# A change to a kernel

A Trainium2 kernel in raw Bass. Each change is traced through the code before it is run; then its result is given, and at the end why.

## The inputs

From the reference program:

~~~python
D_MODEL = 1024
BATCH = 1
SEQ = 512
DEPTH = 1
DEC_BATCH = 8
DEC_SEQ = 1
PAST_LEN = 2048
PAGE_SIZE = 128
MIX_WIDTH = D_MODEL
HEAD_DIM = 64
ATTN_WIDTH = MIX_WIDTH // 2
N_Q_HEADS = ATTN_WIDTH // HEAD_DIM
N_KV_HEADS = 2
GQA_GROUP = N_Q_HEADS // N_KV_HEADS
KV_WIDTH = N_KV_HEADS * HEAD_DIM
WINDOW = 128
GM_WIDTH = MIX_WIDTH - ATTN_WIDTH
GM_GROUPS = 4
GM_DIM = GM_WIDTH // GM_GROUPS
CHUNK = 128
D_FF = 2816
PLE_DIM = 256
IN_COLS = ATTN_WIDTH + 2 * KV_WIDTH + 2 * GM_WIDTH
SPLITS = (ATTN_WIDTH, ATTN_WIDTH + KV_WIDTH, ATTN_WIDTH + 2 * KV_WIDTH,
          ATTN_WIDTH + 2 * KV_WIDTH + GM_WIDTH)
RMS_EPS = 1e-6
LN_EPS = 1e-5
ATTN_SCALE = HEAD_DIM ** -0.5
kernel_name = "hymba_swa_sink_gmlp_macaron_step"
_drawn_inputs = setup_inputs
def setup_inputs(seed: int = 0) -> dict:
    key = jax.random.key(seed)
    ks = iter(jax.random.split(key, 40))
    f32 = jnp.float32
    L, D, F = DEPTH, D_MODEL, D_FF
    def nrm(shape, scale):
        return jax.random.normal(next(ks), shape, f32) * scale
    def gain(shape):
        return 1.0 + nrm(shape, 0.05)
    return {
        "x_prompt": nrm((BATCH, SEQ, D), 1.0),
        "x_sample": nrm((DEC_BATCH, DEC_SEQ, D), 1.0),
        "cache_k_win": nrm((L, DEC_BATCH, WINDOW, N_KV_HEADS, HEAD_DIM), 1.0),
        "cache_v_win": nrm((L, DEC_BATCH, WINDOW, N_KV_HEADS, HEAD_DIM), 1.0),
        "p_prompt": nrm((L, BATCH, SEQ, PLE_DIM), 1.0),
        "p_sample": nrm((L, DEC_BATCH, DEC_SEQ, PLE_DIM), 1.0),
        "g_ffn1": gain((L, D)),
        "w1_ffn1": nrm((L, D, F), D ** -0.5),
        "w3_ffn1": nrm((L, D, F), D ** -0.5),
        "w2_ffn1": nrm((L, F, D), F ** -0.5),
        "g_mix": gain((L, D)),
        "w_in": nrm((L, D, IN_COLS), D ** -0.5),
        "b_in": nrm((L, IN_COLS), 0.02),
        "attn_sinks": nrm((L, N_Q_HEADS), 0.5),
        "gm_ln_g": gain((L, GM_WIDTH)),
        "gm_ln_b": nrm((L, GM_WIDTH), 0.02),
        "gm_w_s": nrm((L, GM_GROUPS, CHUNK, CHUNK), CHUNK ** -0.5),
        "gm_b_s": 1.0 + nrm((L, GM_GROUPS, CHUNK), 0.1),
        "w_out": nrm((L, MIX_WIDTH, D), MIX_WIDTH ** -0.5),
        "b_out": nrm((L, D), 0.02),
        "g_ffn2": gain((L, D)),
        "w1_ffn2": nrm((L, D, F), D ** -0.5),
        "w3_ffn2": nrm((L, D, F), D ** -0.5),
        "w2_ffn2": nrm((L, F, D), F ** -0.5),
        "g_ple": gain((L, D)),
        "w_ple_gate": nrm((L, D, D), D ** -0.5),
        "w_ple_proj": nrm((L, PLE_DIM, D), PLE_DIM ** -0.5),
        "g_final": gain((D,)),
    }
def setup_inputs(seed=0):
    import zlib
    import numpy as np
    out = dict(_drawn_inputs(seed))
    spreads = {}
    factors = {'attn_sinks': 8.0, 'gm_ln_b': 2.855, 'b_out': 3.337, 'g_ffn2': 3.458, 'g_ple': 169.957}
    for name, (base, spread) in spreads.items():
        noise = np.random.default_rng([zlib.crc32(name.encode()), seed]).standard_normal(out[name].shape)
        drawn = base * np.exp(spread * noise) if base else spread * noise
        out[name] = __import__('jax').numpy.asarray(drawn.astype(out[name].dtype))
    for name, factor in factors.items():
        out[name] = (out[name] * factor).astype(out[name].dtype)
    return out
~~~

## The kernel

This version passes the check below. Parts that the changes do not touch are left out, as marked.

~~~python
import collections
from contextlib import ExitStack
import concourse.bass as bass
from concourse import mybir
F32 = mybir.dt.float32
F32R = mybir.dt.float32r
I32 = mybir.dt.int32
ALU = mybir.AluOpType
ACT = mybir.ActivationFunctionType
AX_X = mybir.AxisListType.X
P = 128
D, FF, PLE = 1024, 2816, 256
TP, TS = 512, 8
T = TP + TS
HALF = T // 2
NB = TP // P
KD, KF, KP = D // P, FF // P, PLE // P
HD, NQ, NKV, GQ = 64, 8, 2, 4
# ... lines 19 to 32 left out
LAST_HALVES = tuple((m, h) for h in range(2) for m in range(N_WHOLE, KD))
ITEM_UNIT = (3, 4, 5, 6, 7, 8, 9, 10)
C_BOUT, C_Q, C_K, C_V, C_U, C_G, C_FIN, C_LNG, C_LNB, N_COLS = 32, 40, 44, 45, 46, 50, 54, 62, 66, 70
# ... lines 36 to 43 stand in the diff
X_DIRECT = (0, 1, 4, 5, 6, 7)
X_BY_DVE = (2, 3)
X_BY_ACT = (0, 1, 7, 4, 5, 6)
XO_ORDER = (B11, T1, T2, B21, B22, T3, T4)
# ... lines 48 to 56 stand in the diff
UNITS = ()
for pair_ in range(2, KF // 2):
# ... lines 59 to 67 stand in the diff
N_STD = 8
N_UNIT = len(UNITS)
N_ADDED = KD // 2 * len(DN_CHUNKS)
UNIT_STEPS = ("w_sum13", "w_hi_a", "w_sum24", "w_hi_13", "w_neg_12", "w_lo_a", "w_hi_24", "w_lo_13", "w_hi_22", "w_lo_24",
# ... lines 72 to 79 stand in the diff
    def prep(i):
        kind, *arg = loads[i]
        if kind == "unit":
            return [(name, arg[0]) for name in UNIT_STEPS]
        return [("w", "up", n) for n in arg[0]]
# ... lines 85 to 96 left out
    def put(n, place, *what):
        at[(n, place)] = at.get((n, place), []) + list(what)
# ... lines 99 to 106 left out
    for n, (kind, p, i) in enumerate(UNITS):
# ... lines 108 to 112 left out
        else:
# ... lines 114 to 116 left out
            else:
                put(n + 2, "b", ("h_lo", p))
                put(n + 2, "c", ("hs_lo", p))
    def finish(n):
        kind, p, i = UNITS[n]
        if kind == "dn":
# ... lines 123 to 129 stand in the diff
                steps += side[n]
# ... lines 131 to 141 stand in the diff
                steps.append(("comb", n - 1))
            steps += at.get((n, "a"), []) + q[0]
            steps += [("prod", n, 5), ("seed", n)] + q[1] + at.get((n, "b"), [])
            if behind:
                steps.append(("prod", n - 1, 4))
            steps += [("snap", n, 5)] + q[2] + at.get((n, "c"), []) + [("prod", n, 6)]
            if behind:
                steps += finish(n - 1)
            steps += at.get((n, "d"), []) + q[3] + [("prod", n, 2), ("snap", n, 6)] + at.get((n, "e"), []) + q[4]
            if is_dn:
                steps.append(("dn_b", n))
            steps.append(("prod", n, 3))
# ... lines 154 to 167 stand in the diff
        return [("in", u) for u in range(N_IN)]
    return [("gate", 0), ("proj", 0), ("proj", 1)] + [("gate", m) for m in range(1, KD)]
def weight_plan(steps):
    done, count = {}, 0
    for s in range(2):
        for kind, *arg in steps:
# ... lines 174 to 183 left out
        for key in (last_keys(0) + [("out", m) for m in range(KD)] if s == 0 else last_keys(1)):
# ... lines 185 to 187 left out
    cell, slot, free, raw, index = {}, {}, {}, {}, {}
    def tile(key, s_, parts=1):
# ... lines 190 to 195 left out
        index[key] = len(index)
    for s in range(2):
# ... lines 198 to 228 left out
        if s == 0:
            n = 0
            for key in last_keys(0) + [("out", m) for m in range(KD)]:
                q = key[0] == "in" and IN_ORDER[key[1]][0] == "q"
                tile(key, MIX_SLOTS[n % 4], NKV if q else 3 if key[0] == "out" else 1)
                n += 1
        else:
            for n, key in enumerate(last_keys(1)):
                tile(key, LAST_SLOTS[n % 6])
# ... lines 238 to 244 stand in the diff
        (3, 5): [("kv_turn",)],
        (7, 7): [("ws_sum",)],
# ... lines 247 to 270 left out
    def put(u, k, *stages):
        extra[(u, k)] = list(stages) + extra.get((u, k), [])
# ... lines 273 to 286 left out
    steps = []
# ... lines 288 to 297 left out
def hybrid_decoder_layer(nc, a, o):
    steps = mixer_steps()
    ffn = ffn_steps()
    done, cell, slot, free, raw, index = weight_plan(ffn)
    with ExitStack() as ctx:
        def sb(name, shape, dt=F32, scope=ctx):
            return scope.enter_context(nc.sbuf_tensor(name, shape, dt))
        def skip(scope, nbytes, name):
            sb(name, [P, nbytes // 4], scope=scope)
        def sem(name):
            return ctx.enter_context(nc.semaphore(name))
# ... lines 309 to 316 left out
        sq = sb("sq", [P, T])
        diag = sb("diag", [P, T])
        with ExitStack() as under:
            snap = sb("snap", [P, 2, Q], scope=under)
        ssq = sb("ssq", [P, T])
# ... lines 322 to 330 left out
        with ExitStack() as s:
            wh = sb("w_hi", [P, 14, 512], F32R, s)
            with ExitStack() as under:
                w_raw = sb("w_raw", [P, 14, 512], scope=under)
            wl = sb("w_lo", [P, 14, 512], F32R, s)
# ... lines 336 to 404 left out
        with ExitStack() as s:
            skip(s, W_END + 2 * KD * T * 4, "skip_last")
            p_rows = sb("p_rows", [P, NB, PLE], scope=s)
            ps_rows = sb("ps_rows", [P, PLE], scope=s)
# ... lines 409 to 416 left out
        ps = ctx.enter_context(nc.psum_tensor("ps", [P, 8, 512], F32))
        raw_in = [sem(f"raw_in{i}") for i in range(10)]
        w_hi_ready, w_lo_ready = sem("w_hi_ready"), sem("w_lo_ready")
        unit_done = sem("unit_done")
# ... lines 421 to 423 left out
        p_in, ps_in = sem("p_in"), sem("ps_in")
# ... lines 425 to 428 left out
        x_ready = sem("x_ready")
        xg_hi_ready, xg_lo_ready = sem("xg_hi_ready"), sem("xg_lo_ready")
        p_turned, p_ready = sem("p_turned"), sem("p_ready")
        sq_made = sem("sq_made")
        sq_added = sem("sq_added")
# ... lines 434 to 441 left out
        lo12_in = [sem(f"lo12_in{i}") for i in range(2)]
# ... lines 443 to 448 stand in the diff
        mix_in = sem("mix_in")
# ... lines 450 to 490 left out
        def halves(ap):
            return ap.rearrange("p (h t) -> p h t", h=2)
        def col(c):
            return cols[:, c:c + 1]
        def w_at(t, key):
            c = cell[key]
            return t[:, c:c + 2, :].rearrange("p a c -> p (a c)")
# ... lines 498 to 528 left out
        def banks(first, step):
            return ps[:, first:first + step + 1:step, 0:HALF]
        last_index = {key: i for i, key in enumerate(key for key in index if key[0] == "last")}
        summed = [("up", 0, n) for n in range(4, N_STD)] + [("up", 1, n) for n in range(3, N_STD)]
        first_out = [("in", u) for u in range(8, N_IN)] + [("out", m) for m in range(3)]
# ... lines 534 to 540 stand in the diff
                                                  and key not in next_first)}
        def lo_wait(eng, key):
            if key in by_pool:
                eng.wait_ge(w_lo_ready, by_pool[key] + 1)
            elif key in last_index:
# ... lines 546 to 551 stand in the diff
                eng.wait_ge(gate_lo, late_gates.index(key) + 1)
            else:
                i = summed.index(key)
                eng.wait_ge(lo_in[i % 2], 16 * (i // 2 + 1))
        def std_key(s, arg):
            kind, *rest = arg
            if kind == "next":
                return last_keys(s)[rest[0]]
            return (kind, s, *rest)
# ... lines 561 to 569 left out
        def _(sp_):
            def slot_free(key):
                if free[key]:
                    sp_.wait_ge(unit_done, free[key])
            def load(key, src):
# ... lines 575 to 577 left out
                sp_.dma_start(dst, src).then_inc(raw_in[slot[key]], 16)
            def load_unit(s, n):
                g = N_UNIT * s + n
                kn = k_tiles(n)
                if g >= 2:
                    sp_.wait_ge(w_summed, 4 * (g - 2) + 2)
                    sp_.wait_ge(unit_hi, 4 * (g - 1))
# ... lines 585 to 613 left out
            for h, landed in enumerate((x_in, x_in_right)):
                for b in range(NB):
                    part = slice(h * 512, (h + 1) * 512)
# ... lines 617 to 621 left out
            for name in ("g_mix", "g_ffn2", "g_ple", "b_out"):
                sp_.dma_start(rows[r0:r0 + 8, :], a[name][0].rearrange("(k p) -> k p", p=P)).then_inc(rows_in, 16)
# ... lines 624 to 628 left out
            sp_.dma_start(rows[C_K:C_FIN, :], b_in[512:1792].rearrange("(k p) -> k p", p=P)).then_inc(rows_in, 16)
            sp_.dma_start(rows[C_FIN:C_LNG, :], a["g_final"].rearrange("(k p) -> k p", p=P)).then_inc(rows_in, 16)
            for r0, name in ((C_LNG, "gm_ln_g"), (C_LNB, "gm_ln_b")):
                sp_.dma_start(rows[r0:r0 + GG, :], a[name][0].rearrange("(k p) -> k p", p=P)).then_inc(rows_in, 16)
            load_ffn(0, 2)
            offset = {"q": 0, "k": 512, "v": 640, "u": 768, "g": 1280}
            for u, name in enumerate(IN_ORDER):
                key = ("in", u)
                c0 = offset[name[0]] + (int(name[1]) * P if name[0] in "ug" else 0)
                if name[0] == "q":
                    j = int(name[1])
                    slot_free(key)
                    for c in range(NKV):
                        src = w_dram["w_in"][:, :, c * 256 + j * HD:c * 256 + (j + 1) * HD]
                        dst = w_at(w_raw, key).rearrange("p (k c d) -> p k c d", k=KD, c=NKV)[:, :, c, :]
                        sp_.dma_start(dst, src).then_inc(raw_in[slot[key]], 16)
# ... lines 645 to 647 left out
            for m in range(KD):
# ... lines 649 to 651 left out
                for c in range(NKV):
                    sp_.dma_start(dst[c * HD:(c + 1) * HD, 0:4, :],
                                  wo[c * 256:(c + 1) * 256, m * P:(m + 1) * P].rearrange("(j d) c -> d j c", d=HD)
                                  ).then_inc(raw_in[slot[key]], 16)
                sp_.dma_start(dst[:, 4:8, :], wo[512:1024, m * P:(m + 1) * P].rearrange("(j d) c -> d j c", d=P)
                              ).then_inc(raw_in[slot[key]], 16)
# ... lines 658 to 664 stand in the diff
                m = key[1]
                if key[0] == "gate":
# ... lines 667 to 669 left out
            for b in (2, 3):
                sp_.wait_ge(y_ready[b], 2)
                sp_.dma_start(o["y_prompt"][0, b * P:(b + 1) * P, :], y[:, b, :]).then_inc(out_done, 16)
            sp_.wait_ge(y_ready[NB], 2)
            sp_.dma_start(o["y_sample"].rearrange("b t d -> (b t) d"), y[0:TS, NB, :]).then_inc(out_done, 16)
            sp_.wait_ge(y_ready[0], 2)
            sp_.dma_start(o["y_prompt"][0, 0:P, :], y[:, 0, :]).then_inc(out_done, 16)
            sp_.wait_ge(out_done, 16 * 13)
        @block.scalar
        def _(act):
            def split_hi(key):
                act.wait_ge(raw_in[slot[key]], raw[key])
                nc.scalar.activation(w_at(wh, key), w_at(w_raw, key), ACT.Copy).then_inc(w_hi_ready, 1)
                if key in summed:
                    act.wait_ge(w_hi_ready, index[key] + 1)
                    nc.scalar.activation(w_at(wl, key), w_at(wh, key).bitcast(F32), ACT.Copy,
                                         scale=-1.0).then_inc(w_negated, 1)
            def x_hi(stat, m):
# ... lines 688 to 695 stand in the diff
                nc.scalar.activation(rstd[:, TP:T], ps[:, 7, 8:8 + TS], ACT.Copy).then_inc(rstd_ready, 1)
            def ffn_stage(s):
                for kind, *arg in ffn:
                    if kind in ("w", "hi"):
                        split_hi(std_key(s, arg))
# ... lines 701 to 710 left out
                    elif kind == "xo_hi":
# ... lines 712 to 715 left out
                        else:
                            act.wait_ge(xo_summed, 4 * s + 1 + (T1, T3, T2, T4).index(op))
# ... lines 718 to 726 left out
                    elif kind == "w_hi_13":
                        j, = arg
                        act.wait_ge(w_summed, 4 * (N_UNIT * s + j) + 2)
# ... lines 730 to 743 left out
                    elif kind == "w_hi_22":
# ... lines 745 to 749 left out
                        nc.scalar.activation(w_cells(wh, s, j, "a22"), w_second(s, j, 1), ACT.Copy).then_inc(unit_hi, 1)
# ... lines 751 to 753 left out
                    elif kind == "seed":
                        j, = arg
                        b = 3 * (j % 2)
                        act.wait_ge(unit_done, done[("prod", s, j, 1)])
                        nc.scalar.activation(ps[:, b + 1, 0:Q], ps[:, b, 0:Q], ACT.Copy).then_inc(seeded, 1)
                    elif kind == "snap":
# ... lines 760 to 762 left out
                        act.wait_ge(unit_done, done[("prod", s, j, r)])
                        if g:
                            act.wait_ge(combined, g)
                        nc.scalar.activation(snap[:, 0 if r == 5 else 1, :], ps[:, b + 2 if r == 5 else b, 0:Q], ACT.Copy,
                                             scale=1.0 if UNITS[j][0] == "up" else 0.5).then_inc(snapped, 1)
                    elif kind == "silu":
# ... lines 769 to 772 left out
                        act.wait_ge(combined, g + 1)
                        nc.scalar.activation(t4[:, 2:4, :], t4[:, 2:4, :], ACT.Silu)
                        act.wait_ge(unit_done, done[("prod", s, j, 4)])
                        act.wait_ge(h_ready, 13 * s + 4 + p - 2)
                        nc.scalar.activation(t4[:, 0:2, :], ps[:, b:b + 2, 0:Q], ACT.Silu).then_inc(silu_ready, 1)
                    elif kind == "h_hi":
# ... lines 779 to 781 left out
                        act.wait_ge(unit_done, slot_read(s, p))
                        nc.scalar.activation(flat(hop_hi[:, H_SLOT[p], 0:n, :]), flat(hop[:, H_SLOT[p], 0:n, :]),
                                             ACT.Copy).then_inc(h_hi_ready, 1)
                    elif kind == "hs_hi":
                        p, = arg
                        act.wait_ge(h_summed, 3 * (len(DN_PAIRS) * s + p + 1))
# ... lines 788 to 795 stand in the diff
            act.dma_start(rows[0:KD, :], a["g_ffn1"][0].rearrange("(k p) -> k p", p=P)).then_inc(gain_in, 16)
            act.dma_start(xs_rows[0:TS, :], a["x_sample"].rearrange("b t d -> (b t) d")).then_inc(x_in[NB], 16)
# ... lines 798 to 800 left out
            nc.scalar.activation(sq_rows[0:TS, 1, :], xs_rows[0:TS, :], ACT.Square,
# ... lines 802 to 811 left out
            def first_hi(m):
# ... lines 813 to 815 left out
                else:
                    act.wait_ge(x_by_dve, X_BY_DVE.index(m) + 2)
# ... lines 818 to 856 left out
            for kind, *arg in steps:
# ... lines 858 to 891 left out
                elif kind == "g_turn":
                    g, bank = arg[0], 4
# ... lines 894 to 930 left out
                elif kind == "o_take":
                    i = arg[0]
                    part = slice(256 * (i % 2), 256 * (i % 2) + 256)
                    act.wait_ge(o_made, i + 1)
                    nc.scalar.activation(mix_hi[:, i // 2, part], ps[:, 7, part], ACT.Copy).then_inc(o_hi, 1)
# ... lines 936 to 952 left out
                elif kind == "s_take":
                    act.wait_ge(s_out, 1)
                    for c in range(NKV):
                        part = slice(c * HD, (c + 1) * HD)
                        nc.scalar.activation(mix_hi[part, 0:4, TP:T],
                                             s_o[part, :, c * GQ:(c + 1) * GQ].rearrange("p s j -> p j s"),
                                             ACT.Copy).then_inc(s_hi, 1)
# ... lines 960 to 965 stand in the diff
                split_hi(key)
            spread(3)
            for m in range(N_WHOLE):
                if m:
                    for key in last_keys(1)[5 + m:6 + m]:
# ... lines 971 to 974 left out
                act.wait_ge(sq_added, 28 + m)
                act.wait_ge(x_ready, 24 + m + 1)
                nc.scalar.activation(sq[:], x[:, m, :], ACT.Square).then_inc(sq_made, 1)
# ... lines 978 to 980 left out
            for i, (m, h) in enumerate(LAST_HALVES):
# ... lines 982 to 989 left out
                act.wait_ge(sq_added, 28 + N_WHOLE + (0, 1, 2, 0, 3, 4)[i])
                act.wait_ge(x_ready, 24 + N_WHOLE + i + 1)
                nc.scalar.activation(sq[:, t], x[:, m, t], ACT.Square).then_inc(sq_made, 1)
# ... lines 993 to 1007 left out
        def _(pool):
            def split_lo(key):
# ... lines 1010 to 1021 left out
                pool.wait_ge(w_hi_ready, index[key] + 1)
                nc.gpsimd.tensor_tensor(w_at(wl, key), w_at(w_raw, key), w_at(wh, key).bitcast(F32),
                                        ALU.subtract).then_inc(w_lo_ready, 1)
            def clear_ssq(stat):
# ... lines 1026 to 1038 stand in the diff
                        g = N_UNIT * s + j
                        pool.wait_ge(a2_negated, 2 * g + 1)
                        if g > 1:
                            pool.wait_ge(lo12_in[g % 2], 16 * (g // 2))
                        pool.dma_start(w_cells(wl, s, j, "a12").rearrange("p o (k c) -> p (o k) c", k=k_tiles(j)),
                                       w_part(s, j, 1, 0), accum_op=ALU.add).then_inc(lo12_in[g % 2], 16)
                    elif kind == "w_lo_22":
                        j, = arg
                        g = N_UNIT * s + j
                        pool.wait_ge(a2_negated, 2 * g + 2)
                        if g > 1:
# ... lines 1050 to 1060 stand in the diff
            pool.wait_ge(consts_ready, 3)
            nc.gpsimd.affine_select(out=ident[:], in_=ident[:], compare_op=ALU.not_equal, fill=1.0, base=0,
# ... lines 1063 to 1065 left out
            pool.wait_ge(unit_done, done[("down", 0, KD - 1)])
# ... lines 1067 to 1106 left out
        def _(dve):
# ... lines 1108 to 1112 left out
            def rsqrt(stat=None):
                link(nc.vector.tensor_scalar(rs_i[:], var[:].bitcast(I32), 1, None, ALU.logical_shift_right))
                link(nc.vector.tensor_scalar(rs[:].bitcast(I32), rs_i[:], -1.0, RSQRT_SEED, ALU.mult, ALU.add))
                for i in range(3):
# ... lines 1117 to 1119 left out
                    step = nc.vector.scalar_tensor_tensor(out=rs[:], in0=rs_t[:], scalar=1.5, in1=rs[:], op0=ALU.add,
                                                          op1=ALU.mult)
                    if i == 2 and stat is not None:
                        step.then_inc(root_ready, 1)
                    else:
                        link(step)
            def stat_rsqrt(stat):
                if stat:
                    dve.wait_ge(stat_summed, stat)
# ... lines 1129 to 1138 left out
            def x_lo(stat, m):
                dve.wait_ge(xg_hi_ready, 8 * stat + m + 1)
                nc.vector.scalar_tensor_tensor(out=xg[stat][1][:, m, :], in0=x[:, m, :], scalar=col(8 * stat + m),
                                               in1=xg[stat][0][:, m, :].bitcast(F32),
                                               op0=ALU.mult, op1=ALU.subtract).then_inc(xg_lo_ready, 1)
# ... lines 1144 to 1146 left out
            def ffn_stage(s):
                if s:
                    dve.wait_ge(out_done, 16 * 8)
                for kind, *arg in ffn:
                    if kind == "lo" and arg[0] == "last":
                        key = std_key(s, arg)
# ... lines 1153 to 1158 stand in the diff
                        if f == 0:
                            dve.wait_ge(rstd_ready, 2 * (2 * s + 1))
                        else:
                            dve.wait_ge(silu_ready, 13 * s + f)
                        dve.wait_ge(unit_done, done[("up", s, 2 * f)])
                        nc.vector.tensor_tensor(halves(ta), pair(STD_PAIR[2 * f]), halves(rstd[:]),
                                                ALU.mult).then_inc(a_ready, 1)
                    elif kind == "swi_b":
# ... lines 1167 to 1170 left out
                        dve.wait_ge(unit_done, done[("up", s, 2 * f + 1)])
# ... lines 1172 to 1178 left out
                    elif kind == "xn":
# ... lines 1180 to 1188 left out
                        else:
                            nc.vector.scalar_tensor_tensor(
                                out=xo_raw[:, B21:B22 + 1:B22 - B21, m - 4, :], in0=halves(x[:, m, :]),
                                scalar=g_col, in1=halves(rstd[:]), op0=ALU.mult, op1=ALU.mult).then_inc(xn_made, 1)
# ... lines 1193 to 1299 left out
                    elif kind == "h":
# ... lines 1301 to 1305 left out
                        dve.wait_ge(combined, g + 1)
                        right = hop[:, H_SLOT[p], slice(*h_rows(p)), :]
                        nc.vector.tensor_tensor(right, right, t4[:, 2:4, :], ALU.mult)
                        dve.wait_ge(unit_done, done[("prod", s, j, 4)])
                        nc.vector.tensor_tensor(hop[:, H_SLOT[p], B21:B11 + 1, :], t4[:, 0:2, :], ps[:, b:b + 2, 0:Q],
                                                ALU.mult).then_inc(h_ready, 1)
                    elif kind == "h_sum":
# ... lines 1313 to 1316 left out
                        nc.vector.tensor_tensor(h[:, T1:T3 + 1, :], h[:, T4:T4 + 1, :].broadcast_to([P, 2, Q]),
                                                h[:, B11:B22 + 1, :], ALU.subtract).then_inc(h_summed, 1)
                        dve.wait_ge(h_summed, before + 1)
                        nc.vector.tensor_tensor(h[:, T2, :], h[:, B22, :], h[:, T1, :], ALU.subtract).then_inc(h_summed, 1)
                        dve.wait_ge(h_summed, before + 2)
                        nc.vector.tensor_tensor(h[:, T4, :], h[:, B21, :], h[:, T2, :], ALU.subtract).then_inc(h_summed, 1)
                    elif kind == "h_lo":
# ... lines 1324 to 1328 left out
                        nc.vector.tensor_tensor(flat(hop_lo[:, H_SLOT[p], 0:n, :]), flat(hop[:, H_SLOT[p], 0:n, :]),
                                                flat(hop_hi[:, H_SLOT[p], 0:n, :]).bitcast(F32),
                                                ALU.subtract).then_inc(h_lo_ready, 1)
                    elif kind == "hs_lo":
                        p, = arg
                        dve.wait_ge(hs_hi_ready, len(DN_PAIRS) * s + p + 1)
                        nc.vector.tensor_tensor(flat(hop_lo[:, H_SLOT[p], 3:7, :]), flat(hop[:, H_SLOT[p], 3:7, :]),
                                                flat(hop_hi[:, H_SLOT[p], 3:7, :]).bitcast(F32),
                                                ALU.subtract).then_inc(hs_lo_ready, 1)
# ... lines 1338 to 1352 stand in the diff
                        nc.vector.tensor_tensor(p_lo[:], p_t[:], p_hi[:].bitcast(F32), ALU.subtract).then_inc(pple_lo, 1)
# ... lines 1354 to 1356 left out
            def first_x_lo(m):
# ... lines 1358 to 1362 left out
                nc.vector.scalar_tensor_tensor(out=h_lo[:, m, 0:TP], in0=src, scalar=col(m),
                                               in1=h_hi[:, m, 0:TP].bitcast(F32), op0=ALU.mult,
                                               op1=ALU.subtract).then_inc(xg_lo_ready, 1)
# ... lines 1366 to 1371 left out
            def first_lo(n):
                key = first_up[n]
                dve.wait_ge(w_hi_ready, index[key] + 1)
                nc.vector.tensor_tensor(w_at(wl, key), w_at(w_raw, key), w_at(wh, key).bitcast(F32),
                                        ALU.subtract).then_inc(up_lo, 1)
# ... lines 1377 to 1414 left out
            for kind, *arg in steps:
# ... lines 1416 to 1484 left out
                elif kind == "o_take":
                    i = arg[0]
                    part = slice(256 * (i % 2), 256 * (i % 2) + 256)
# ... lines 1488 to 1547 left out
                elif kind == "s_build":
# ... lines 1549 to 1553 left out
                    for c in range(NKV):
                        part = slice(c * HD, (c + 1) * HD)
# ... lines 1556 to 1589 left out
                elif kind == "s_lo":
                    for c in range(NKV):
                        part = slice(c * HD, (c + 1) * HD)
# ... lines 1593 to 1646 left out
            def last_root(part, i):
# ... lines 1648 to 1651 left out
                step = nc.vector.scalar_tensor_tensor(out=rs[:, c], in0=rs_t[:, c], scalar=1.5, in1=rs[:, c], op0=ALU.add,
# ... lines 1653 to 1694 left out
        def _(pe):
# ... lines 1696 to 1704 left out
            def unit(key, src, p, ready=None, between=()):
# ... lines 1706 to 1713 left out
                ins.then_inc(unit_done, 1)
            def stat_sum(stat):
                pe.wait_ge(sq_added, 9 * stat)
                for b in range(NB):
                    turn(ps[:, 6, b * P:(b + 1) * P], ssq[:, b * P:(b + 1) * P])
                pe.transpose(ps[0:TS, 7, P:2 * P], ssq[:, TP:T], ident[:]).then_inc(stat_summed, 1)
            def stat_out(stat):
                pe.wait_ge(root_ready, stat + 1)
                for b in range(NB):
                    turn(ps[:, 6, b * P:(b + 1) * P], rs[:, b:b + 1].broadcast_to([P, P]))
                turn(ps[:, 7, 8:8 + TS], rs[0:TS, NB:NB + 1].broadcast_to([TS, P]), TS).then_inc(stat_spread, 1)
            def turn(dst, src, n=P):
                return pe.transpose(dst, src, ident[0:n, 0:n])
            def product(s, n, r):
                g = N_UNIT * s + n
                name, op, bank, first = PRODUCT[r]
# ... lines 1730 to 1737 left out
                if n == 0:
                    pe.wait_ge(xo_lo_ready, 7 * s + XO_ORDER.index(op) + 1)
                if r == 1:
                    if n == 0:
# ... lines 1742 to 1747 stand in the diff
                            pe.wait_ge(x_added, N_ADDED * s + KD // 2 * p + i_ + 1)
                        elif i_:
# ... lines 1750 to 1752 left out
                elif r == 5 and n >= 2:
                    pe.wait_ge(combined, N_UNIT * s + n - 1)
# ... lines 1755 to 1760 left out
                elif r == 4:
                    pe.wait_ge(combined, g + 1)
                kn = k_tiles(n)
                cc = cell[("unit", s, n)] + CELL[name]
                for k in range(kn):
                    if kind == "up":
                        hi = xo_hi[:, op, k, :]
                        lo = xo_t4_lo[:, k, :] if op == T4 else xo_lo[:, op, k, :]
                    else:
                        p = DN_CHUNKS[c][k]
                        hi, lo = hop_hi[:, H_SLOT[p], op, :], hop_lo[:, H_SLOT[p], op, :]
# ... lines 1772 to 1779 left out
                ins.then_inc(unit_done, 1)
            def down(s, m):
                key = ("last", s, m // 4)
                lo_wait(pe, key)
                if m == 0:
                    pe.wait_ge(ab_ready, 4 * s + 4)
                    pe.wait_ge(h_lo_ready, 11 * (s + 1))
# ... lines 1787 to 1802 stand in the diff
                        for h in range(2):
                            row = (B21, B22)[h] if k else (B11, T1)[h]
                            ins = pe.matmul(ps[:, bank + step * h, 0:HALF], w[:, cc, w0:w0 + P],
                                            m_[:, H_SLOT[LAST_PAIR], row, :], start=(k == 0 and n == 0),
                                            stop=(k == 1 and n == 2))
                ins.then_inc(unit_done, 1)
# ... lines 1809 to 1812 left out
            def ffn_stage(s, vectors=None):
                src = xg[2 * s]
                for kind, *arg in ffn:
                    if kind == "up":
                        n, = arg
                        ready, between = None, []
                        if n < 3:
                            if s:
                                pe.wait_ge(x_ready, 8 + 6 + n)
# ... lines 1822 to 1841 left out
                        unit(("up", s, n), src, STD_PAIR[n], ready, between)
                    elif kind == "prod":
                        product(s, *arg)
# ... lines 1845 to 1858 stand in the diff
            pe.wait_ge(x_in[NB], 16)
            for m in range(KD):
                ins = turn(ps[:, 6, m * TS:(m + 1) * TS], xs_rows[0:TS, m * P:(m + 1) * P], TS)
# ... lines 1862 to 1882 left out
            for kind, *arg in steps:
                if kind == "gemm":
                    u, k = arg
                    key = ("in", u)
                    if k == 0:
                        if u < 2:
                            pe.wait_ge(x_ready, 7 + u)
# ... lines 1890 to 1935 left out
                elif kind == "g_turn":
                    g = arg[0]
                    bank = 4
# ... lines 1939 to 1956 left out
                elif kind == "scores":
# ... lines 1958 to 1969 left out
                    for c in range(NKV):
                        part = slice(c * HD, (c + 1) * HD)
# ... lines 1972 to 1990 left out
                elif kind == "values":
# ... lines 1992 to 1996 left out
                    for r in range(2):
# ... lines 1998 to 2000 left out
                        for k in ks:
                            for c in range(NKV):
                                part = slice(c * HD, (c + 1) * HD)
# ... lines 2004 to 2148 left out
    arrays, ins, outs = {}, {}, {}
# ... lines 2150 to 2152 left out
        ins[name] = nc.dram_tensor(f"in_{name}_dram", arr.shape, _mybir.dt.from_np(arr.dtype),
                                   kind="ExternalInput").ap()
# ... lines 2155 to 2159 left out
~~~

## The check

Each version is built for the chip and then run in the instruction-level simulator with its race detector on. The run must end, and the outputs must be finite and agree with the reference within bounds. A version can fail by a data race, a semaphore race, a deadlock, NaN or inf, wrong values, a read of memory that it has not written, or a refusal by the build. The simulator fills memory that was never written with NaN and refuses most reads of bytes that still belong to an earlier tile.

## Change 1, to the kernel above

~~~diff
--- before.py
+++ after.py
@@ -36,8 +36,8 @@
 Q = HALF
 N_IN = 14
 SLOT_CELL = (1, 3, 5, 8, 10, 12)
-MIX_SLOTS = (2, 0, 3, 1)
-LAST_SLOTS = (2, 3, 4, 5, 0, 1)
+MIX_SLOTS = (3, 0, 2, 1)
+LAST_SLOTS = (5, 3, 0, 2, 1, 4)
 CELL = {"a22": 0, "a11": 1, "a12": 2, "s1": 3, "s3": 4, "s2": 5, "s4": 6}
 B21, B11, B22, T1, T3, T2, T4 = range(7)
 X_BANK = (2, 3, 4, 5, 6, 4, 5, 7)
@@ -48,9 +48,8 @@
 PRODUCT = {1: ("a11", B11, 0, True), 5: ("s1", T1, 2, True), 4: ("a22", T4, 0, False), 6: ("s2", T2, 0, False),
            2: ("a12", B21, 1, False), 3: ("s4", B22, 2, False), 7: ("s3", T3, 0, False)}
 STD_PAIR = (0, 1, 2, 3, 0, 1, 2, 3)
-LAST_DOWN_BANKS = (((6, 1), (0, 1), (4, 1), (2, 1), (6, 1), (0, 1), (4, 1), (2, 1)),
-                   ((6, 1), (0, 1), (4, 1), (2, 1), (0, 1), (2, 1), (0, 1), (6, 1)))
-P_BANK = (6, 4)
+LAST_DOWN_BANKS = (6, 3, 1, 6, 3, 1, 6, 4)
+P_BANK = (6, 0)
 DN_CHUNKS = ((0, 1, 2, 3), (4, 5, 6), (7, 8, 9))
 LAST_PAIR = 10
 H_SLOT = (2, 3, 0, 1, 2, 3, 0, 1, 2, 3, 0)
@@ -59,9 +58,9 @@
     UNITS += (("up", pair_, 0),)
     for chunk_, pairs_ in enumerate(DN_CHUNKS):
         if pair_ == pairs_[-1] + 1:
-            UNITS += tuple(("dn", chunk_, i) for i in range(KD // 2 - (pair_ == LAST_PAIR)))
+            UNITS += tuple(("dn", chunk_, i) for i in range(KD // 2 - 2 * (pair_ == LAST_PAIR)))
     UNITS += (("up", pair_, 1),)
-UNITS += (("dn", len(DN_CHUNKS) - 1, KD // 2 - 1),)
+UNITS += tuple(("dn", len(DN_CHUNKS) - 1, i) for i in (2, 3))
 UNIT_OF = {unit_: n for n, unit_ in enumerate(UNITS)}
 DN_PAIRS = tuple(p for pairs_ in DN_CHUNKS for p in pairs_)
 LAST_CELL = (1, 3)
@@ -72,8 +71,8 @@
               "w_lo_22")
 def ffn_loads():
     loads = [("up", (0, 1, 2)), ("up", (3, 4, 5)), ("up", (6, 7)), ("unit", 0)]
-    loads += [("unit", n) for n in range(1, N_UNIT)]
-    return loads + [("last",)]
+    loads += [("unit", n) for n in range(1, N_UNIT - 1)]
+    return loads + [("last",), ("unit", N_UNIT - 1)]
 def ffn_steps():
     loads = ffn_loads()
     steps = []
@@ -123,7 +122,7 @@
             return [("dn_d", n)]
         return [] if i else [("silu", n)]
     for l, (kind, *arg) in enumerate(loads):
-        ahead = prep(l + 1) if kind != "last" and loads[l + 1][0] != "last" else []
+        ahead = prep(l + 1) if l + 1 < len(loads) and loads[l + 1][0] != "last" else []
         if kind == "up":
             for n in arg[0]:
                 steps.append(("up", n))
@@ -131,11 +130,15 @@
         elif kind == "unit":
             n, = arg
             is_dn = UNITS[n][0] == "dn"
-            if loads[l + 1][0] == "unit":
+            if n < N_UNIT - 2:
                 q = [ahead[0:1], ahead[1:3], ahead[3:6], ahead[6:8], ahead[8:11]]
+            elif n == N_UNIT - 2:
+                q = [[], [], [("hi", "last", 0)], [("lo", "last", 0)], [("hi", "last", 1)]]
+                put(n, "f", ("lo", "last", 1))
             else:
-                q = [[], [], [("hi", "last", 0)], [("lo", "last", 0)], [("hi", "last", 1)]]
-                put(n, "f", ("lo", "last", 1), ("hi", "next", 0), ("lo", "next", 0))
+                q = [[("p_take", 0), ("p_take", 1), ("x_hi", 4)], [("x_lo", 0), ("x_lo", 1)], [("x_hi", 5), ("x_lo", 2)],
+                     [("x_lo", 3)], [("hi", "next", 0), ("sq", 0)]]
+                put(n, "f", ("sq", 1), ("sq", 2), ("x_lo", 4), ("lo", "next", 0))
             behind = loads[l - 1][0] == "unit"
             steps.append(("prod", n, 1))
             if behind:
@@ -154,14 +157,24 @@
             if is_dn:
                 steps.append(("dn_a", n))
             steps += at.get((n, "f"), []) + [("prod", n, 7)]
+            if n == N_UNIT - 1:
+                steps += [("sq", 3), ("down", 6), ("comb", n), ("prod", n, 4), ("x_add", 6), *finish(n), ("x_hi", 6)]
+                steps += [("x_lo", 5), ("hi", "next", 1), ("sq", 4), ("x_lo", 6), ("down", 7), ("x_add", 7), ("sq", 5)]
+                steps += [("x_hi", 7), ("lo", "next", 1), ("p_split",), ("x_lo", 7), ("p_split_lo",), ("sq", 6)]
+                steps += [("sq", 7), ("hi", "next", 2), ("lo", "next", 2)]
         else:
-            n = N_UNIT - 1
-            steps += [("down", 0), ("comb", n), ("prod", n, 4), ("x_add", 0), *finish(n), ("down", 1), ("x_add", 1)]
-            behind = {3: [("p_turn", 0)], 4: [("p_turn", 1)], 5: [("p_take", 0), ("hi", "next", 1), ("lo", "next", 1)],
-                      6: [("p_take", 1), ("p_split",)]}
-            for m in range(2, KD):
-                steps += [("down", m), ("x_lo", m - 2), ("x_add", m)] + behind.get(m, [])
-            steps += [("x_lo", 6), ("x_lo", 7), ("p_split_lo",), ("hi", "next", 2), ("lo", "next", 2)]
+            n = N_UNIT - 2
+            part = [ahead[0:2], ahead[2:4], ahead[4:7], ahead[7:8], ahead[8:9], ahead[9:11]]
+            for m in range(6):
+                steps.append(("down", m))
+                if m == 0:
+                    steps += [("comb", n), ("prod", n, 4)]
+                steps += part[m] + [("x_add", m)]
+                if m == 0:
+                    steps += finish(n)
+                elif m > 1:
+                    steps.append(("x_hi", m - 2))
+            steps.append(("p_turn",))
     return steps
 def last_keys(s):
     if s == 0:
@@ -238,7 +251,7 @@
     return done, cell, slot, free, raw, index
 def mixer_steps():
     extra = {
-        (1, 2): [("stat_sum",)],
+        (1, 3): [("stat_sum",)],
         (1, 4): [("cache_turn",)],
         (2, 0): [("stat_spread",), ("evac", 0), ("evac", 1)],
         (3, 1): [("ws_turn",)],
@@ -443,6 +456,7 @@
         seeded, snapped, combined = sem("seeded"), sem("snapped"), sem("combined")
         kept_added, x_added = sem("kept_added"), sem("x_added")
         w_negated, last_lo, out_lo = sem("w_negated"), sem("last_lo"), sem("out_lo")
+        next_lo = sem("next_lo")
         lo_in = [sem(f"lo_in{i}") for i in range(2)]
         xn_made, xo_summed = sem("xn_made"), sem("xo_summed")
         xo_hi_ready, xo_lo_ready = sem("xo_hi_ready"), sem("xo_lo_ready")
@@ -534,7 +548,7 @@
         low_steps = [("gemm", u - 2, 7) for u in range(8, N_IN)] + [("gemm", 12, 7), ("gemm", 13, 2), ("out", 0, 4)]
         late_gates = [("gate", m) for m in range(4, KD)]
         first_up = [("up", 0, n) for n in range(4)]
-        next_first = []
+        next_first = last_keys(0)[:3] + last_keys(1)[:3]
         by_pool = {key: i for i, key in enumerate(key for key in index if key[0] != "last"
                                                   and key not in summed and key not in first_out
                                                   and key not in late_gates and key not in first_up
@@ -546,6 +560,8 @@
                 eng.wait_ge(last_lo, last_index[key] + 1)
             elif key in first_out:
                 eng.wait_ge(out_lo, first_out.index(key) + 1)
+            elif key in next_first:
+                eng.wait_ge(next_lo, next_first.index(key) + 1)
             elif key in first_up:
                 eng.wait_ge(up_lo, first_up.index(key) + 1)
             elif key in late_gates:
@@ -658,7 +674,7 @@
             sp_.wait_ge(unit_done, done[("out", 0)])
             sp_.wait_ge(out_done, 16 * 8)
             load_ffn(1)
-            sp_.wait_ge(unit_done, done[("prod", 1, N_UNIT - 2, 4)])
+            sp_.wait_ge(unit_done, done[("prod", 1, N_UNIT - 3, 4)])
             sp_.dma_start(p_rows[:], a["p_prompt"][0, 0].rearrange("(b p) c -> p b c", p=P)).then_inc(p_in, 16)
             sp_.dma_start(ps_rows[0:TS, :], a["p_sample"][0].rearrange("b t c -> (b t) c")).then_inc(ps_in, 16)
             for key in last_keys(1):
@@ -688,8 +704,10 @@
                 act.wait_ge(x_ready, 8 * stat + m - 7)
                 nc.scalar.activation(xg[stat][0][:, m, :], x[:, m, :], ACT.Copy,
                                      scale=col(8 * stat + m)).then_inc(xg_hi_ready, 1)
-                act.wait_ge(sq_added, 9 * stat + m - 8)
-                nc.scalar.activation(sq[:], x[:, m, :], ACT.Square).then_inc(sq_made, 1)
+            def square(stat, m, bufs):
+                act.wait_ge(x_ready, 8 * stat + m - 7)
+                act.wait_ge(sq_added, max(9 * stat + m - 7 - len(bufs), 9 * stat - 8))
+                nc.scalar.activation(bufs[m % len(bufs)][:], x[:, m, :], ACT.Square).then_inc(sq_made, 1)
             def spread(stat):
                 act.wait_ge(stat_spread, stat + 1)
                 nc.scalar.activation(rstd[:, 0:TP], ps[:, 6, :], ACT.Copy).then_inc(rstd_ready, 1)
@@ -788,8 +806,10 @@
                         act.wait_ge(unit_done, slot_read(s, p))
                         nc.scalar.activation(flat(hop_hi[:, H_SLOT[p], 3:7, :]), flat(hop[:, H_SLOT[p], 3:7, :]),
                                              ACT.Copy).then_inc(hs_hi_ready, 1)
-                    elif kind == "x_add":
+                    elif kind == "x_hi":
                         x_hi(2 * s + 1, *arg)
+                    elif kind == "sq":
+                        square(2 * s + 1, *arg, (sq, diag))
                     elif kind == "p_split" and s:
                         act.wait_ge(p_ready, KP)
                         nc.scalar.activation(p_hi[:], p_t[:], ACT.Copy).then_inc(pple_hi, 1)
@@ -960,6 +980,7 @@
             for m in range(KD):
                 split_hi(mix_keys[N_IN + m + 3])
                 x_hi(2, m)
+                square(2, m, (sq,))
             act.wait_ge(out_done, 16 * 8)
             ffn_stage(1)
             for key in last_keys(1)[3:6]:
@@ -1026,13 +1047,13 @@
                 if stat > 1:
                     pool.wait_ge(stat_summed, stat - 1)
                 nc.gpsimd.memset(ssq[:], 0.0).then_inc(sq_added, 1)
-            def add_square(stat, m):
-                pool.wait_ge(sq_added, 9 * stat - 8)
+            def add_square(stat, m, buf=sq):
+                pool.wait_ge(sq_added, 9 * stat + m - 8)
                 pool.wait_ge(sq_made, 8 * stat + m - 7)
-                nc.gpsimd.tensor_tensor(ssq[:], ssq[:], sq[:], ALU.add).then_inc(sq_added, 1)
+                nc.gpsimd.tensor_tensor(ssq[:], ssq[:], buf[:], ALU.add).then_inc(sq_added, 1)
             def ffn_stage(s):
                 for kind, *arg in ffn:
-                    if kind == "w" or kind == "lo" and arg[0] == "next":
+                    if kind == "w":
                         split_lo(std_key(s, arg))
                     elif kind == "w_neg_12":
                         j, = arg
@@ -1050,11 +1071,12 @@
                             pool.wait_ge(lo22_in[g % 2], 16 * (g // 2))
                         pool.dma_start(w_cells(wl, s, j, "a22").rearrange("p o (k c) -> p (o k) c", k=k_tiles(j)),
                                        w_part(s, j, 1, 1), accum_op=ALU.add).then_inc(lo22_in[g % 2], 16)
-                    elif kind == "x_add":
-                        if arg[0] == 0:
-                            pool.wait_ge(combined, N_UNIT * (s + 1))
+                    elif kind == "sq":
+                        m, = arg
+                        if m == 0:
+                            pool.wait_ge(kept_added, N_ADDED * (s + 1))
                             clear_ssq(2 * s + 1)
-                        add_square(2 * s + 1, *arg)
+                        add_square(2 * s + 1, m, (sq, diag)[m % 2])
             nc.gpsimd.memset(ident[:], 0.0).then_inc(consts_ready, 1)
             nc.gpsimd.memset(ones[:], 1.0).then_inc(consts_ready, 1)
             nc.gpsimd.memset(var[:], 1.0).then_inc(consts_ready, 1)
@@ -1153,6 +1175,11 @@
                         dve.wait_ge(w_hi_ready, index[key] + 1)
                         nc.vector.tensor_tensor(w_at(wl, key), w_at(w_raw, key), w_at(wh, key).bitcast(F32),
                                                 ALU.subtract).then_inc(last_lo, 1)
+                    elif kind == "lo":
+                        key = std_key(s, arg)
+                        dve.wait_ge(w_hi_ready, index[key] + 1)
+                        nc.vector.tensor_tensor(w_at(wl, key), w_at(w_raw, key), w_at(wh, key).bitcast(F32),
+                                                ALU.subtract).then_inc(next_lo, 1)
                     elif kind == "swi_a":
                         f, = arg
                         n = 4 * s + f
@@ -1338,15 +1365,15 @@
                     elif kind == "x_add":
                         m, = arg
                         dve.wait_ge(unit_done, done[("down", s, m)])
-                        dve.wait_ge(x_added, N_ADDED * (s + 1) - (m < KD - 2))
-                        nc.vector.scalar_tensor_tensor(out=halves(x[:, m, :]), in0=banks(*LAST_DOWN_BANKS[s][m]), scalar=0.5,
+                        dve.wait_ge(x_added, N_ADDED * (s + 1) - (2 if m < 4 else 1 if m < 6 else 0))
+                        nc.vector.scalar_tensor_tensor(out=halves(x[:, m, :]), in0=banks(LAST_DOWN_BANKS[m], 1), scalar=0.5,
                                                        in1=halves(x[:, m, :]), op0=ALU.mult,
                                                        op1=ALU.add).then_inc(x_ready, 1)
                     elif kind == "x_lo":
                         x_lo(2 * s + 1, *arg)
                     elif kind == "p_take" and s:
                         k, = arg
-                        dve.wait_ge(p_turned, k + 1)
+                        dve.wait_ge(p_turned, 1)
                         take_turned(p_t[:, k, :], k).then_inc(p_ready, 1)
                     elif kind == "p_split_lo" and s:
                         dve.wait_ge(pple_hi, 1)
@@ -1742,6 +1769,8 @@
                         pe.wait_ge(ab_ready, 4 * s + 3)
                     elif n == 1:
                         pe.wait_ge(a_ready, 4 * s + 4)
+                    elif n == N_UNIT - 1:
+                        pe.wait_ge(x_ready, 16 * s + 5)
                     else:
                         kind_, p, i_ = UNITS[n - 2]
                         if kind_ == "dn":
@@ -1787,16 +1816,16 @@
                 elif m == 1:
                     pe.wait_ge(h_ready, 13 * s + 13)
                 elif m == 2:
+                    pe.wait_ge(combined, N_UNIT * (s + 1) - 1)
+                elif m < 6:
+                    pe.wait_ge(x_ready, 16 * s + m - 2)
+                elif m == 6 and s:
+                    pe.wait_ge(p_ready, 2)
+                elif m == 6:
+                    pe.wait_ge(x_ready, 4)
+                else:
                     pe.wait_ge(combined, N_UNIT * (s + 1))
-                elif m == 3:
-                    pe.wait_ge(x_added, N_ADDED * (s + 1))
-                elif s == 0:
-                    pe.wait_ge(x_ready, m - 3)
-                elif m < 7:
-                    pe.wait_ge(x_ready, 16 + (2, 4, 5)[m - 4])
-                else:
-                    pe.wait_ge(p_ready, 2)
-                bank, step = LAST_DOWN_BANKS[s][m]
+                bank, step = LAST_DOWN_BANKS[m], 1
                 for k in range(2):
                     cc, w0 = cell[key] + k, m % 4 * P
                     for n, (w, m_) in enumerate(((wh, hop_hi), (wh, hop_lo), (wl, hop_hi))):
@@ -1845,14 +1874,15 @@
                     elif kind == "down":
                         down(s, *arg)
                     elif kind == "p_turn" and s:
-                        k, = arg
-                        if k == 0:
-                            pe.wait_ge(p_in, 16)
-                            pe.wait_ge(ps_in, 16)
-                        pe.wait_ge(x_ready, 16 + (1, 3)[k])
-                        for b in range(NB):
-                            turn(ps[:, P_BANK[k], b * P:(b + 1) * P], p_rows[:, b, k * P:(k + 1) * P])
-                        turn(ps[:, 7, k * TS:(k + 1) * TS], ps_rows[0:TS, k * P:(k + 1) * P], TS).then_inc(p_turned, 1)
+                        pe.wait_ge(p_in, 16)
+                        pe.wait_ge(ps_in, 16)
+                        pe.wait_ge(x_ready, 16 + 4)
+                        pe.wait_ge(x_added, N_ADDED * 2 - 1)
+                        for k in range(KP):
+                            for b in range(NB):
+                                turn(ps[:, P_BANK[k], b * P:(b + 1) * P], p_rows[:, b, k * P:(k + 1) * P])
+                            ins = turn(ps[:, 7, k * TS:(k + 1) * TS], ps_rows[0:TS, k * P:(k + 1) * P], TS)
+                        ins.then_inc(p_turned, 1)
             pe.wait_ge(consts_ready, 4)
             pe.wait_ge(gain_in, 16)
             pe.transpose(ps[:, 7, 0:KD], rows[0:KD, :], ident[0:KD, 0:KD]).then_inc(cols_turned, 1)
~~~

### Trace

1. Hunks in order.
   - Constants: MIX_SLOTS, LAST_SLOTS; LAST_DOWN_BANKS becomes one list with step 1; P_BANK is (6, 0).
   - UNITS: the last `dn` chunk splits 2 + 2 around `up` 10,1.
   - ffn_loads: `last` moves before the final unit.
   - ffn_steps: new fillers q, new tail after unit N_UNIT-1, new `last` branch.
   - mixer: `stat_sum` moves to (1,3).
   - New semaphore `next_lo`; `next_first` holds six keys; lo_wait gets a branch for it.
   - SP: p_rows load waits on `prod` of N_UNIT-3.
   - ACT: `square` leaves x_hi and uses buffers sq and diag; `x_hi` and `sq` steps.
   - Pool: add_square chains on sq_added, clear waits on kept_added.
   - DVE: `lo next`, new x_added thresholds, new banks, p_turned of 1.
   - PE: unit N_UNIT-1 waits on x_ready, new waits in `down`, merged p_turn.

2. Unit numbers. Pairs 2 to 9 give 16 `up` units and 8 `dn` units, indices 0 to 23. Pair 10 gives up(10,0)=24, dn(2,0)=25, dn(2,1)=26, up(10,1)=27, and the last line adds dn(2,2)=28, dn(2,3)=29. N_UNIT is 30 and N_ADDED is 4*3=12. Both are the same as before.

3. Loads end with unit 28, `last`, unit 29. For unit 28 `ahead` is empty because the next load is `last`. For `last`, `ahead` is the 11 UNIT_STEPS of unit 29, cut 0:2, 2:4, 4:7, 7:8, 8:9, 9:11: all 11 appear once. For unit 29 `l + 1 < len(loads)` is false, so nothing is indexed past the end. `behind` is false for unit 29, and the `last` branch emits comb, prod 4 and finish of 28 itself. No unit is combined twice.

4. Banks. Unit 28 has b=3*(28%2)=0, banks 0 to 2; unit 29 has b=3, banks 3 to 5. Downs use 6-7, 3-4, 1-2, 6-7, 3-4, 1-2, 6-7, 4-5.
   - down 2 on banks 1-2 waits for combined 30(s+1)-1, the comb of unit 28. PRODUCT puts product 4 in bank b+0 only, so banks 1 and 2 are free by then.
   - down 3, 4, 5 wait for x_ready 16s+1, +2, +3, the reads of down 0, 1, 2: matching pairs.
   - Unit 29 product 1 in bank 3 waits for x_ready 16s+5, the x_add of down 4: covered.
   - down 7 on 4-5 waits for combined 30(s+1): covered.

5. p_turn uses banks 6, 0 and 7. `x_ready, 16 + 4` frees 6-7 after down 3. Bank 0 is guarded by `x_added, N_ADDED * 2 - 1` = 23. This means that the 23rd x_added stands for the last read of unit 28's bank 0. down 6 then waits for p_ready 2 before reusing bank 6, which DVE supplies in unit 29's q[0], so that part has a supplier.

6. What increments x_added? PE's product 1 waits `x_added, N_ADDED * s + KD // 2 * p + i_ + 1` for the `dn` unit two back before overwriting bank b. Bank b gets product 4, and product 4 itself waits `combined, g + 1`. So the release of bank b must follow product 4 and cannot be in comb. In the passing code down 2 (banks 4-5) waited for combined while down 3 (banks 2-3) waited for x_added, which shows the same division. A later step than product 4 in the list is finish(n), which for a `dn` unit is `[("dn_d", n)]`. The body of dn_d is left out.

7. Which engine runs dn_d? It adds into x from PSUM. Pool's ffn_stage shows only w, w_neg_12, w_lo_22 and the square step, and Pool has no PSUM access by the Trainium skill's PSUM page. ACT has no two-tensor add and PE writes only PSUM. That leaves DVE, whose list has the long gap at 1193 to 1299.

8. Now the x_add waits: `x_added, N_ADDED * (s + 1) - (2 if m < 4 else 1 if m < 6 else 0)`. For s=0: m=0..3 need 10, m=4,5 need 11, m=6,7 need 12. Trace DVE in order.
   - Unit 27 runs finish(26) as its behind step, so x_added is 10.
   - `last`, m=0: comb 28, then x_add 0 needs 10: met. Then finish(28) makes 11.
   - x_add 1, 2, 3 need 10; x_add 4, 5 need 11: met.
   - Unit 29 tail: `("down", 6), ("comb", n), ("prod", n, 4), ("x_add", 6), *finish(n), ("x_hi", 6)`.
   - x_add 6 needs 12, while x_added is 11. The twelfth increment is dn_d of unit 29, in finish(29), the next DVE work after x_add 6.

9. Could the twelfth come from elsewhere? Exactly 12 `dn` units exist in a stage, and p_turn's threshold of 23 with product 1's formula fixes one increment for each. The first stage starts from 0, so no surplus exists. The DVE stream processes `for kind, *arg in ffn` in list order, so dn_d cannot pass the blocked wait. In the old tail x_add 0 also preceded finish(29), but it needed only 11; x_add 6 came long after. The new tail pairs the early place with the full threshold.

10. Consequences: DVE stays at x_added >= 12. PE can run product 4 and down 7 (combined 30 is met), then stops for x_ready 7 in the mixer. ACT stops at x_hi 6, which needs x_ready 7. Nobody else can raise x_added. This occurs in stage 0 on every schedule.

11. Remaining places. ACT's `sq` 0 waits for sq_added >= 1, the clear, which waits for kept_added 12. ssq lies over snap, so this clear must follow the last snap read; the readers of snap and the kept_added increment are left out, so whether comb 29 still reads snap stays open. add_square m waits for 9*stat+m-8, a proper chain; with two buffers ACT square 2 needs 9+2-7-2=2, that is square 0 added: correct. `next_lo` is issued by DVE in order last_keys(0)[:3], then last_keys(1)[:3], matching next_first. For first_out overlap, lo_wait tests first_out earlier, but its keys start at u=8 and so do not collide with the first three inputs. The x_lo and x_hi orders of 0 to 5 have their x_ready suppliers earlier.

12. Weighing: the possible snap/ssq overlap depends on unseen lines; the DVE self-wait at x_add 6 follows from printed thresholds and list order, with only dn_d's body inferred from bank reuse. The forecast is that the first FFN stage stops with DVE waiting for an increment that it would itself issue next.

Verdict before the run: it deadlocks (chance of passing: 7 in 100).

### Result

The version deadlocked.

~~~text
DeadlockException: Deadlock detected!
simulate(): machine quiescent with 12 timeline(s) still parked — deadlock:
  Core 0: DVE waits for an instruction of its own.
  Core 0: DVE is stuck at I-4518 (TensorScalarPtr, kernel.py:1369): x_added (Sem165) is 11 and must be >= 12. DVE I-4520 (TensorScalarPtr, kernel.py:1325) would add 1, but comes 1 instruction after this wait, on the same engine; 12 more instructions would add to it.
  Core 0: PL is stuck at I-3100 (TensorTensor, kernel.py:1053): sq_made (Sem137) is 4 and must be >= 5. ACT I-1573 (Activation, kernel.py:710) would add 1, but comes 3 instructions after I-1568, where ACT is stuck; 30 more instructions would add to it.
  Core 0: SP is stuck at I-312 (DMACopy, kernel.py:660): unit_done (Sem112) is 226 and must be >= 227. PE I-9731 (Matmult, kernel.py:1728) would add 1, but comes 48 instructions after I-9676, where PE 
~~~

## Trying a fix

Steps 8 and 9 found it: DVE I-4518, `x_add` 6 in stage 0, needs `x_added` 12 and has 11; I-4520, likely dn_d of unit 29, comes behind it. Repair the order: `*finish(n)` before `("x_add", 6)`, threshold kept. The cut PE line is not needed.

~~~diff
--- before.py
+++ after.py
@@ -159,5 +159,5 @@
             steps += at.get((n, "f"), []) + [("prod", n, 7)]
             if n == N_UNIT - 1:
-                steps += [("sq", 3), ("down", 6), ("comb", n), ("prod", n, 4), ("x_add", 6), *finish(n), ("x_hi", 6)]
+                steps += [("sq", 3), ("down", 6), ("comb", n), ("prod", n, 4), *finish(n), ("x_add", 6), ("x_hi", 6)]
                 steps += [("x_lo", 5), ("hi", "next", 1), ("sq", 4), ("x_lo", 6), ("down", 7), ("x_add", 7), ("sq", 5)]
                 steps += [("x_hi", 7), ("lo", "next", 1), ("p_split",), ("x_lo", 7), ("p_split_lo",), ("sq", 6)]
~~~

With `*finish(n)` first, DVE raises `x_added` to 12 before `x_add` 6 asks for it. PE has product 4 ahead of any wait for `x_add` 6, so finish needs nothing from `x_add` 6. No count or space changes. ACT's `x_hi` 6 then gets `x_ready` 7 and Pool its fifth square. The mixer with its moved `stat_sum` and slots, and stage 1 with `p_turn`, have not run yet and may hide a second fault in left-out lines; a pass is somewhat more likely. Chance of passing: 69 in 100.

The patched version passed the check.

The run confirms the order: the patched version ends and passes, though it was not run on a chip. The patch cures the fault and keeps the threshold of 12, so `x_add` 6 still waits for all 12 increments of `x_added` in stage 0. It gives up only the place of `x_add` 6 ahead of `finish(29)`, a place that the threshold of 12 made unusable. That dn_d is the supplier is inferred, because its body is left out.

## Why change 1 failed

An engine cannot pass a wait whose remaining supplier is later in its own stream; the code's step lists and the message give this rule. Before the change, `finish(n)` of the last unit followed only `x_add` 0, whose threshold was one lower, and the steps with the full threshold came long after it.

A chip would hang too: the Trainium skill calls VectorE's queue strict FIFO, and semaphore waits hold on hardware. Not run there.

The trace in hindsight. The forecast was right. Step 8 decided it, with step 9 excluding another supplier; both hold.

Step 7 rested on left-out lines: dn_d on DVE was inferred, and the message confirms a DVE supplier without naming the step. Step 10's ACT stop fits the reported sq_made 4.

Step 11's doubt, whether comb 29 still reads snap when ssq is cleared, stayed open on left-out lines. The patched version keeps those lines and passed, which closes the doubt for the simulator.

To carry over. When a tail is reordered so that a step moves ahead of another on the same engine, recount each semaphore threshold of the moved step: the increments listed before it on that engine, together with those that other engines can make without it, must reach the threshold.
